# A change to a kernel

A Trainium2 kernel in Tile. Each change is traced through the code before it is run; then its result is given, and at the end why.

## The inputs

From the reference program:

~~~python
D_MODEL = 1024
BATCH = 1
SEQ = 512
DEPTH = 2
N_MIXERS = 4
RMS_EPS = 1e-6
LN_EPS = 1e-5
NEG_INF = -1e30
BIG = 1e9
D_FF = -(-8 * D_MODEL // (3 * 256)) * 256
CONV_WIDTH = 31
NSA_HEAD_DIM = 64
NSA_HEADS = D_MODEL // NSA_HEAD_DIM
NSA_KV_GROUPS = 4
NSA_CMP_BLOCK = 32
NSA_CMP_STRIDE = 16
NSA_SLC_BLOCK = 64
NSA_TOP_N = 16
NSA_LOCAL_BLOCKS = 2
NSA_WINDOW = 512
NSA_Q_CHUNK = 32
NSA_PROJ = NSA_HEADS * NSA_HEAD_DIM + 6 * NSA_KV_GROUPS * NSA_HEAD_DIM + 3 * NSA_HEADS
ROPE_THETA = 500000.0
ROPE_DIMS = NSA_HEAD_DIM // 4
S5_GROUP = 16
S5_STATE = 64
S5_N_GROUPS = D_MODEL // S5_GROUP
POOL_WINDOWS = (2, 4, 8, 16)
POOL_GROUP = D_MODEL // len(POOL_WINDOWS)
kernel_name = 'hybrid_conv_nsa_s5_pool_trunk'
~~~

The reference program's inputs, by name, type and shape:

~~~text
x: float32 [1, 512, 1024]
positions: int32 [512]
norm_mix: float32 [2, 1024]
norm_ffn: float32 [2, 1024]
ffn_w_in: float32 [2, 1024, 5632]
ffn_w_out: float32 [2, 2816, 1024]
conv_w_in: float32 [1, 1024, 2048]
conv_b_in: float32 [1, 2048]
conv_w_dw: float32 [1, 31, 1024]
conv_b_dw: float32 [1, 1024]
conv_ln_g: float32 [1, 1024]
conv_ln_b: float32 [1, 1024]
conv_w_out: float32 [1, 1024, 1024]
nsa_w_in: float32 [1, 1024, 2608]
nsa_q_gain: float32 [1, 64]
nsa_k_gain: float32 [1, 3, 64]
nsa_cmp_pos: float32 [1, 2, 32, 64]
nsa_cmp_w1: float32 [1, 2, 2048, 64]
nsa_cmp_b1: float32 [1, 2, 64]
nsa_cmp_w2: float32 [1, 2, 64, 64]
nsa_w_out: float32 [1, 1024, 1024]
s5_lam_re: float32 [0, 64, 64]
s5_lam_im: float32 [0, 64, 64]
s5_log_step: float32 [0, 64]
s5_b_re: float32 [0, 64, 64, 16]
s5_b_im: float32 [0, 64, 64, 16]
s5_c_re: float32 [0, 64, 16, 64]
s5_c_im: float32 [0, 64, 16, 64]
s5_d: float32 [0, 1024]
s5_w_glu: float32 [0, 1024, 2048]
s5_b_glu: float32 [0, 2048]
pool_w: float32 [0, 4, 256, 256]
pool_scale: float32 [0, 1024]
~~~

## The kernel

This version passes the check below. Parts that the changes do not touch are left out, as marked.

~~~python
import math
from contextlib import ExitStack
import numpy as np
import concourse.bass as bass
import concourse.tile as tile
from concourse import mybir
from concourse._compat import with_exitstack
F32 = mybir.dt.float32
F32R = mybir.dt.float32r
BF16 = mybir.dt.bfloat16
I32 = mybir.dt.int32
AF = mybir.ActivationFunctionType
ALU = mybir.AluOpType
AX = mybir.AxisListType
PSUM = bass.MemoryType.PSUM
P = 128
T = 512
D = 1024
NK = 8
FF = 2816
NF = 22
DH = 64
TAPS = 31
NCMP = 31
NEG = -1e30
RMS_EPS = 1e-6
LN_EPS = 1e-5
SCALE = DH ** -0.5
NGRP = 4
REP = 4
V_NM0, V_NF0, V_NM1, V_NF1 = 0, 8, 16, 24
V_BA, V_BG, V_BDW, V_LNG, V_LNB = 32, 40, 48, 56, 64
V_QG, V_QGP, V_KG, V_KGP = 72, 73, 74, 77
V_CB = 80
V_INVF, V_SGN, V_ISR, V_NISR = 82, 83, 84, 85
NVEC = 86
C_ID = 0
C_CADD = 128
C_CMUL = C_CADD + 256
NCST = C_CMUL + 128
N_MASK = 0
N_VM = 128
N_SEL = N_VM + 256
N_ST = N_SEL + 64
N_E = N_ST + 12
NNSA = N_E + 768
# ... lines 47 to 53 stand in the diff
TAB_K = 0
PRELOAD = True
SUM_V = (0, 3)
NSA_HOOKS = ("", "", "a", "b", "", "", "", "lc")
LOADQ = "sync"
FIN7 = 7
FINA = True
UF_BUFS = 3
BAND_BUFS = 3
BAND_V = (3,)
QV_ORDER = (0, 1, 2, 3, 4, 5, 6, 7, 8, 9)
MIDS = {4: ("k2",), 5: ("k3",), 6: ("k4",), 7: ("k5",)}
POSTS = {4: ("qy0", "m"), 5: ("o",), 7: ("n0",)}
VHOOKS = ((("qy1", "n1"), ("n2", "n3"), ("p", "p0", "p1")), (("p2",), (), ()))
LATE = ("p3",)
# ... lines 69 to 76 stand in the diff
PMB = 4
Q2B = 3
STB = 3
SCB = 1
WARMS = {3: 3, 6: 9, 7: 4, "t": 2, "m": 7, "r": 9}
EVAC_V = ((), (1, 3))
W_AT = (6, 12)
FFN_H = (5, 7)
STK_P = (0,)
OUT_N = 256
OHA = 4
OLAG = 0
SPLIT = {7: 2}
SHARE = {3: 8}
EH = 2
T1B = 1
QA_TAG = "qsq"
VW = (304, 256)
def _two_pi_pieces():
    rest, out = 2.0 * math.pi, []
    for _ in range(4):
        e = math.floor(math.log2(rest))
        q = 2.0 ** (e - 4)
        piece = math.floor(rest / q) * q
        out.append(piece)
        rest -= piece
    out.append(float(np.float32(rest)))
    return out
@with_exitstack
def trunk(ctx: ExitStack, tc: tile.TileContext, A, out):
    nc = tc.nc
    cst = ctx.enter_context(tc.tile_pool(name="cst", bufs=1))
    xp = ctx.enter_context(tc.tile_pool(name="xp", bufs=1))
    wp = ctx.enter_context(tc.tile_pool(name="wp", bufs=3))
# ... lines 111 to 114 left out
    def nm(s):
        cnt[0] += 1
        return f"{s}_{cnt[0]}"
    units = []
    def add(name, i, cols):
        units.append((A[name][i], cols))
# ... lines 121 to 155 left out
    def after(a, b):
        if b is not None:
            tc.add_manual_dep(a.ins, b.ins.name, mybir.DependencyInfo(
                mybir.DependencyClass.NoSync, mybir.DependencyReason.DATA), reason="order")
        return a
# ... lines 161 to 165 left out
        t = wp.tile([P, 1024], F32, tag="wr", name=f"wr{i}")
        nc.sync.dma_start(t[:, :cols], ap)
        raws[i] = t
    def w_hi(i):
# ... lines 170 to 173 left out
        hi = wp.tile([P, 1024], F32R, tag="wh", name=f"wh{i}", bufs=2)
        lo = wp.tile([P, 1024], F32R, tag="wl", name=f"wl{i}", bufs=2)
        after(nc.scalar.activation(hi[:, :cols], raws[i][:, :cols], AF.Copy), pin.get(AF))
        split[i] = (hi, lo)
    def w_lo(i=None):
        i = state["next"] if i is None else i
        if i in los or i >= len(units):
            return
        cols = units[i][1]
        hi, lo = split[i]
        after(nc.vector.tensor_tensor(lo[:, :cols], raws[i][:, :cols], hi[:, :cols], ALU.subtract), pin.get(ALU))
        los.add(i)
    def next_w(ahead=True):
        i = state["next"]
        w_hi(i)
        w_lo(i)
        state["next"] += 1
        if ahead:
            w_hi(i + 1)
        for k in range(i, i + 4):
            w_dma(k)
        return split[i]
    zb = cst.tile([P, T], BF16, name="zb")
    nc.vector.memset(zb, 0.0)
    if PRELOAD:
        dummy = cst.tile([P, 1], F32, name="dummy")
        nc.scalar.activation(dummy, zb[:, :1], AF.Copy)
    vec = cst.tile([P, NVEC], F32, name="vec")
    nc.sync.dma_start(vec, A["vec"])
    x = [xp.tile([P, T], F32, tag=f"x{m}", name=f"x{m}") for m in range(NK)]
    for m in range(NK):
        nc.sync.dma_start(x[m], A["xT"][m])
        if m in (0, 2, 4):
            w_dma(m // 2)
    npe = len(PE_CONV)
    cx0 = ExitStack()
# ... lines 210 to 219 stand in the diff
        return vec[:, col:col + n]
    ones1 = cst.tile([P, 1], F32, name="ones1")
    nc.gpsimd.memset(ones1, 1.0 / D)
    onesb = cst.tile([P, P], F32, name="onesb")
    nc.gpsimd.memset(onesb, 1.0 / D)
    halfpi = cst.tile([P, 1], F32, name="halfpi")
    nc.gpsimd.memset(halfpi, math.pi / 2)
    def mm3(ps, wh, wl, xh, xl, first, last):
        nc.tensor.matmul(ps, wh, xh, start=first, stop=False)
        nc.tensor.matmul(ps, wh, xl, start=False, stop=False)
        nc.tensor.matmul(ps, wl, xh, start=False, stop=last)
    def rsqrt(pool, a, rows, n, tag, eng=None):
        y = pool.tile([rows, n], F32, tag=tag + "y", name=nm("rsy"), bufs=1)
        t = pool.tile([rows, n], F32, tag=tag + "t", name=nm("rst"), bufs=1)
        nc.vector.tensor_scalar(t.bitcast(I32), a.bitcast(I32), 1, None, ALU.logical_shift_right)
        nc.vector.tensor_scalar(y.bitcast(I32), t.bitcast(I32), -1.0, float(0x5F3759DF), ALU.mult, ALU.add)
        for _ in range(3):
            if eng is nc.gpsimd:
                eng.tensor_tensor(t, y, y, ALU.mult)
                eng.tensor_tensor(t, t, a, ALU.mult)
                eng.tensor_scalar(t, t, -0.5, 1.5, ALU.mult, ALU.add)
                eng.tensor_tensor(y, y, t, ALU.mult)
                continue
            nc.vector.scalar_tensor_tensor(t, y, -0.5, y, ALU.mult, ALU.mult)
            nc.vector.tensor_tensor(t, t, a, ALU.mult)
            nc.vector.scalar_tensor_tensor(y, t, 1.5, y, ALU.add, ALU.mult)
        return y
    def warm(ps, n, behind=None):
        for _ in range(n):
            after(nc.tensor.matmul(ps, zb[:, :P], zb, start=True, stop=True), behind)
    hh, hl = [None] * NK, [None] * NK
    def split_x(m, gcol):
# ... lines 252 to 254 left out
        nc.scalar.activation(hh[m], x[m], AF.Copy, scale=g)
        nc.vector.scalar_tensor_tensor(hl[m], x[m], g, hh[m], ALU.mult, ALU.subtract)
    def sum_x(m, acc, eng=None, on_v=False):
# ... lines 258 to 260 left out
        else:
            nc.scalar.activation(sq, x[m], AF.Square)
# ... lines 263 to 272 left out
        ps = pool.tile([P, T], F32, tag=tag, name=nm("ssq"))
# ... lines 274 to 278 left out
    def norm_b(r, pool, tag):
        ps2 = pool.tile([P, T], F32, tag=tag, name=nm("rbc"))
        for t in range(4):
            nc.tensor.matmul(ps2[:, t * P:(t + 1) * P], r[:, t:t + 1].to_broadcast([P, P]), ident,
                             start=True, stop=True)
        R = tp.tile([P, T], F32, tag="Rb", name=nm("Rb"), bufs=1)
        nc.scalar.activation(R, ps2, AF.Copy)
        return R
    def proj_start(pool, tag, xh, xl, hooks=None, pre=None):
# ... lines 288 to 291 left out
        for i in range(4):
            wh, wl = next_w()
            for k2 in range(2):
                k = 2 * i + k2
                if pre and k + 1 < NK:
                    pre(k + 1)
                for m in range(4):
                    c = slice(k2 * T + m * P, k2 * T + (m + 1) * P)
                    mm3(pss[m], wh[:, c], wl[:, c], xh[k], xl[k], k == 0, k == NK - 1)
# ... lines 301 to 305 left out
    def proj_tile(pool, tag, xh=None, xl=None, mid=None):
        xh, xl = xh or hh, xl or hl
        ps = pool.tile([P, T], F32, tag=tag, name=nm("pp"))
        wh, wl = next_w()
        for k in range(NK):
            c = slice(k * P, (k + 1) * P)
            mm3(ps, wh[:, c], wl[:, c], xh[k], xl[k], k == 0, k == NK - 1)
# ... lines 313 to 317 left out
    def conv_module():
        acc = new_acc()
        with ExitStack() as cx:
            cp = cx.enter_context(tc.tile_pool(name="cp", bufs=1, side="right"))
            ct = cx.enter_context(tc.tile_pool(name="ct", bufs=2, side="right"))
            pa = cx.enter_context(tc.tile_pool(name="pa", bufs=1, space=PSUM))
            px = ExitStack()
            pm = px.enter_context(tc.tile_pool(name="pm", bufs=4, space=PSUM))
            pc = px.enter_context(tc.tile_pool(name="pc", bufs=2, space=PSUM))
            warm(pc.tile([P, T], F32, tag="pc", name="warm"), WARM0)
            u = [cp.tile([P, 32 + T], F32, tag=f"u{i}", name=f"u{i}") for i in range(NK)]
            for i in range(NK):
                nc.gpsimd.memset(u[i][:, :32], 0.0)
            vch = [t[:, 32:] for t in u]
            vt = [None] * NK
            band = {}
            def make_band(j, eng, late=False):
                t = cp.tile([P, 320, 16], F32, tag="bd", bufs=BAND_BUFS, name=f"bd{j}")
                b_ = eng.tensor_tensor(t, i16[:, None, :].to_broadcast([P, 320, 16]),
                                       wtab[:, j, :].unsqueeze(2).to_broadcast([P, 320, 16]), ALU.mult)
                if late:
                    tc.keep_in_program_order(b_)
                band[j] = t
            pend = [pm.tile([P, T], F32, tag="pm", name=nm("pp")) for _ in range(2)]
            for k in range(NK):
                split_x(k, V_NM0)
                if k % 2 == 0:
                    wh, wl = next_w()
                if k == TAB_K:
                    load_tables()
                for m in range(2):
                    c = slice(k % 2 * 256 + m * P, k % 2 * 256 + (m + 1) * P)
                    mm3(pend[m], wh[:, c], wl[:, c], hh[k], hl[k], k == 0, k == NK - 1)
                sum_x(k, acc, nc.gpsimd, k in SUM_V)
            for n in range(BAND_BUFS):
                if n in BAND_V:
                    with tc.high_priority(offset=BAND_OFF):
                        make_band(n, nc.vector)
                else:
                    make_band(n, nc.gpsimd, n == 0)
            R = norm_b(norm_a(acc, pa, "pa"), pa, "pa")
            last = {}
            def glu(i, pA, pG):
# ... lines 361 to 367 stand in the diff
                    ar, gr = (z.rearrange("p (t r) -> p t r", r=8) for z in (ar, gr))
                else:
                    dst = u[i][:, 32:]
                last["glu"] = nc.vector.scalar_tensor_tensor(dst, ar, v(V_BA + i), gr, ALU.add, ALU.mult)
            def wtap(i, j):
                return wdw[:, i * TAPS + j:i * TAPS + j + 1]
            def conv_dve(i):
                c = pc.tile([P, T], F32, tag="pc", name=f"cv{i}")
                nc.vector.tensor_scalar(c, u[i][:, 2:2 + T], wtap(i, 0), v(V_BDW + i), ALU.mult, ALU.add)
                for j in range(1, TAPS):
                    dst = vch[i] if j == TAPS - 1 else c
                    last["dve"] = nc.vector.scalar_tensor_tensor(dst, u[i][:, 2 + j:2 + j + T], wtap(i, j), c,
                                                                 ALU.mult, ALU.add)
                vt[i] = vch[i]
            def conv_share(i):
                c = sh["part", i] = pc.tile([P, T], F32, tag="pc", name=f"cs{i}")
                for j in range(TAPS - SHARE[i], TAPS):
                    first = j == TAPS - SHARE[i]
                    z = nc.vector.scalar_tensor_tensor(c, u[i][:, 2 + j:2 + j + T], wtap(i, j), sh["s"] if first else c,
                                                       ALU.mult, ALU.subtract if first else ALU.add)
                    if first:
                        after(z, last["dve"])
            def conv_pool(i):
                c = cp.tile([P, T], F32, tag=f"cq{i}", name=f"cq{i}")
                nc.gpsimd.tensor_scalar(c, u[i][:, 2:2 + T], wtap(i, 0), v(V_BDW + i), ALU.mult, ALU.add)
                for j in range(1, TAPS - SHARE.get(i, 0)):
                    t = ct.tile([P, T], F32, tag="ptap", bufs=3, name=nm("ptap"))
                    nc.scalar.activation(t, u[i][:, 2 + j:2 + j + T], AF.Copy, scale=wtap(i, j))
                    nc.gpsimd.tensor_tensor(c, c, t, ALU.add)
                vt[i] = c
            def views():
                z = tc.dram_tile([8, P, 64], F32, name=nm("swap"))
                return z.rearrange("r p t -> p r t"), z.rearrange("r (c g) t -> (r c) g t", g=8)
            def conv_pe_load(i):
                f = cp.tile([P, 8, 68], F32, tag="uf", bufs=UF_BUFS, name=f"uf{i}")
                nc.gpsimd.memset(f[:, :, :4], 0.0)
                chan, phase = views()
                nc.sync.dma_start(chan, u[i][:, 32:].rearrange("p (r t) -> p r t", r=8))
                nc.sync.dma_start(f[:, :, 4:], phase)
                return f
# ... lines 408 to 413 stand in the diff
                    for g in range(n):
                        for s in range(5):
                            for e in range(EH):
                                m = 8 // EH
                                b = (5 * (g0 + g) + s) * 8 + m * e
                                w = band[j][:, b:b + m, :].rearrange("p a b -> p (a b)")
                                last["conv"] = nc.tensor.matmul(
# ... lines 421 to 495 stand in the diff
                if i in PE_CONV:
                    ups[i] = conv_pe_load(i)
                else:
                    with tc.high_priority(offset=-100000):
                        (conv_dve if i in DVE_CONV else conv_pool)(i)
# ... lines 501 to 513 stand in the diff
            for i in range(1, NK):
                pA = proj_tile(pm, "pm")
                glu(i - 1, *pend)
                after_glu(i - 1)
                pG = proj_tile(pm, "pm")
                pend = (pA, pG)
                at(i)
            glu(NK - 1, *pend)
            after_glu(NK - 1)
            at(8)
            rs = ln_rows()
            px.close()
            po = cx.enter_context(tc.tile_pool(name="po", bufs=6, space=PSUM, reuse_waits="tile"))
            ah, al = [], []
            def ln_out(i):
                nc.vector.tensor_tensor(vch[i], vch[i], rs, ALU.mult)
                y = ct.tile([P, T], F32, tag="A", bufs=3, name=f"lny{i}")
                if i == 0:
                    box["a"] = [cp.tile([P, NK, T], F32R, tag="bd", bufs=BAND_BUFS, name=f"a{s}") for s in range(2)]
                h_, l_ = (z[:, i, :] for z in box["a"])
                for z in (h_, y):
                    nc.scalar.activation(z, vch[i], AF.Silu, scale=v(V_LNG + i), bias=v(V_LNB + i))
                nc.vector.tensor_tensor(l_, y, h_, ALU.subtract)
                ah.append(h_)
                al.append(l_)
            box = {}
            pss = proj_start(po, "po", ah, al, pre=ln_out)
            acc = new_acc()
            for m in range(NK):
                ps = pss[m] if m < 4 else proj_tile(po, "po", ah, al)
                nc.vector.tensor_tensor(x[m], x[m], ps, ALU.add)
                finish_x(m, V_NF0, acc, FINA and fin(m))
        return acc
    def ffn(acc, gnext):
        with ExitStack() as cx:
            fp = cx.enter_context(tc.tile_pool(name="fp", bufs=1, side="right", reuse_waits="tile"))
            ft = cx.enter_context(tc.tile_pool(name="ft", bufs=2, side="right", reuse_waits="tile"))
            pm = cx.enter_context(tc.tile_pool(name="fpm", bufs=6, space=PSUM, reuse_waits="tile"))
            pa = cx.enter_context(tc.tile_pool(name="fpa", bufs=2, space=PSUM, reuse_waits="tile"))
            box = {}
            def norm_1():
                box["r"] = norm_a(acc, pa, "pa")
            def norm_2():
                box["R"] = norm_b(box["r"], pa, "pa")
            pss = proj_start(pm, "pm", hh, hl, {FFN_H[0]: norm_1, FFN_H[1]: norm_2})
            R = box["R"]
            ah, al = [], []
            def act(f, pG, pU):
# ... lines 562 to 569 left out
                nc.scalar.activation(h_, y, AF.Copy)
                nc.vector.tensor_tensor(l_, y, h_, ALU.subtract)
# ... lines 572 to 575 left out
            for f in range(2, NF):
                pG = proj_tile(pm, "pm")
                pU = proj_tile(pm, "pm")
                act(f, pG, pU)
            acc = new_acc() if gnext is not None else None
            for m in range(NK):
                ps = pm.tile([P, T], F32, tag="pm", name=nm("fo"))
                for b, n in ((0, 8), (8, 8), (16, 6)):
                    wh, wl = next_w()
                    for k in range(n):
                        c = slice(k * P, (k + 1) * P)
# ... lines 587 to 591 left out
                else:
                    n = OUT_N if m == NK - 1 else T
# ... lines 594 to 597 left out
    def rope_tables():
# ... lines 599 to 601 left out
        nc.gpsimd.dma_start(pos, A["positions"].partition_broadcast(P))
# ... lines 603 to 616 left out
        nc.scalar.activation(cosT, n, AF.Sin, bias=halfpi, scale=-1.0)
# ... lines 618 to 620 left out
    def nsa(acc, cosT, sinT, gnext):
        cx = ExitStack()
        def pool(cxx, name, bufs, **kw):
            return cxx.enter_context(tc.tile_pool(name=name, bufs=bufs, **kw))
# ... lines 625 to 629 left out
        def consts(p):
            z = qk.tile([P, T], F32, tag="q2", name="cn", bufs=Q2B)
            nc.sync.dma_start(z[:, :256], A["cn"][:, N_VM:N_VM + 256])
            ez = [qk.tile([64, T], F32, tag=t, name=nm("cne"), bufs=b) for t, b in (("q2", Q2B), ("sc", 1))]
            for i in range(2):
                nc.sync.dma_start(ez[i][:, :384], A["cn"][:64, N_E + 384 * i:N_E + 384 * i + 384])
            sel = p.tile([P, 76], F32, name="sel")
            nc.sync.dma_start(sel, A["cn"][:, N_SEL:N_E])
            nc.sync.dma_start(mask[:, 384:], A["cn"][:, N_MASK:N_MASK + 128])
            er = p.tile([64, 6, P], F32R, name="er")
            def split_c():
                for i in range(2):
                    nc.scalar.activation(er[:, 3 * i:3 * i + 3], ez[i][:, :384].rearrange("p (a b) -> p a b", a=3), AF.Copy)
# ... lines 643 to 648 left out
        def qk_rs(C, ps, n, scale=1.0):
            p = C["p"]
            a = p.tile([P, T], F32, tag=QA_TAG, name=nm("qa"), bufs=SQB if QA_TAG == "qsq" else 1)
            nc.scalar.activation(a, ps, AF.Copy)
# ... lines 653 to 660 left out
            nc.vector.tensor_copy(y2[:, :, :, :n], y.rearrange("p (t n) -> p t n", t=4).unsqueeze(2)
                                  .to_broadcast([P, 4, 2, n]))
            py = p2.tile([P, T], F32, tag="p2", name=nm("qyt"))
            for t in range(4):
                nc.tensor.transpose(py[:64, t * P:(t + 1) * P], y2[:, t].rearrange("p a n -> p (a n)"), ident)
            ys = p.tile([64, T], F32R, tag="qys", name=nm("qys"), bufs=2)
            nc.scalar.activation(ys, py[:64], AF.Copy, scale=scale)
            nc.vector.scalar_tensor_tensor(ys[32:], py[32:64], scale, ys[32:], ALU.mult, ALU.subtract)
            return ys
        def qk_norm(C, q, c, y, dst, pp, tag):
            bc = pp.tile([P, T], F32, tag=tag, name=nm("bc"))
            after(nc.tensor.matmul(bc, C["er"][:, c, :], y, start=True, stop=True), pin.get("pe"))
# ... lines 673 to 686 left out
        def load_w1(c):
            t = ap_.tile([P, 2, 8, DH], F32, tag="w1v", name=f"w1_{c}", bufs=2)
            getattr(nc, LOADQ).dma_start(t, A["cw1"][c])
# ... lines 690 to 694 left out
        def loads():
            for c in (1, 0):
                load_w1(c)
                for par in range(2):
                    nc.gpsimd.dma_start(w2[par * 64:par * 64 + 64, c], A["cw2"][c])
# ... lines 700 to 705 left out
        def nsa_hooks():
            f = {"l": loads, "c": C["split"], "a": norm_1, "b": norm_2}
            hs = {}
            for i, z in enumerate(NSA_HOOKS):
# ... lines 710 to 716 left out
        def cmp_move(c):
            kb[c] = qk.tile([P, 8, 2, 66], F32, tag="S", name=f"kb{c}", bufs=STB)
            for par in range(2):
                nc.gpsimd.dma_start(kb[c][:, :, par, 64:], A["cpos"][:, c])
# ... lines 721 to 725 left out
        def post_1(q, gc):
            sq = kp.tile([P, T], F32, tag="qsq", name=nm("qsq"), bufs=SQB)
            nc.scalar.activation(sq, q, AF.Square)
            nc.scalar.activation(q, q, AF.Copy, scale=v(gc))
# ... lines 730 to 770 left out
        def k_move(c):
            k2s = []
            for par in range(2):
                hs = slice(par * 64, par * 64 + 64)
# ... lines 775 to 779 left out
        def k_stack(c):
# ... lines 781 to 783 left out
            for par in range(2):
                k2 = box["k2", c][par]
                hs = slice(par * 64, par * 64 + 64)
                tag = f"kst{c}" if par else f"ks{br}{a}"
                t = ap_.tile([P, T], F32R, tag=tag, name=nm("kst"))
                nc.scalar.activation(t, k2, AF.Copy)
                nc.vector.tensor_tensor(kl[hs], k2[hs], t[hs], ALU.subtract)
                kst[br, 2 * a + par] = t
        def cmp_mlp(c):
# ... lines 793 to 800 left out
            cb = kp.tile([P, 1], F32, name=f"cb{c}")
            nc.vector.tensor_tensor(cb, z[:, 64:65], v(V_CB + c), ALU.add)
            hv = hid[:, :, :31]
            nc.vector.tensor_scalar(hv, z[:, :64].rearrange("p (a n) -> p a n", a=2)[:, :, :31], cb, None, ALU.add)
# ... lines 805 to 808 left out
            nc.scalar.activation(t, t, AF.Tanh, scale=math.sqrt(2.0 / math.pi))
# ... lines 810 to 812 left out
        def cmp_out(c):
            hid = box["hid", c]
            for a in range(2):
                pks = [p2.tile([P, DH], F32, tag="p2", name=nm("pk")) for _ in range(1 + c)]
                if c == 0:
                    pk = pks[0]
                    for par in range(2):
                        hs = slice(par * 64, par * 64 + 64)
# ... lines 821 to 827 left out
                else:
                    h4 = kp.tile([P, 4, 32], F32, tag="h4", name=nm("h4"))
                    nc.vector.tensor_copy(h4, hid[:, a:a + 1, :].to_broadcast([P, 4, 32]))
                    for par in range(2):
                        hs = slice(par * 64, par * 64 + 64)
                        nc.tensor.matmul(pks[par], h4[hs].rearrange("p r n -> p (r n)"), w2[hs, 1, :],
                                         start=True, stop=True)
                    for jj in range(2):
# ... lines 836 to 839 left out
                        vch_ = ap_.tile([P, P], F32R, name=f"vch{a}{jj}")
                        vcl_ = ap_.tile([P, P], F32R, name=f"vcl{a}{jj}")
                        nc.scalar.activation(vch_, vm, AF.Copy)
                        nc.vector.tensor_tensor(vcl_, vm, vch_, ALU.subtract)
# ... lines 844 to 846 left out
        def q_pair(p):
            a = p // 2
            sc = qk.tile([P, 4, 2, 64], F32, tag="sc", name=nm("sc"), bufs=1)
            def move(jj):
                q = oT[2 * p + jj]
                box["q2", jj] = []
                for par in range(2):
                    hs = slice(par * 64, par * 64 + 64)
# ... lines 855 to 858 left out
            def stacks(jj):
                j = 2 * p + jj
                S2 = qk.tile([P, 1088], F32R, tag="S", name=nm("St"), bufs=STB)
                for par in range(2):
                    ls = slice(64 - par * 64, 128 - par * 64)
# ... lines 864 to 867 left out
                    else:
                        nc.scalar.activation(S, q2, AF.Copy)
                    nc.vector.tensor_tensor(S[ls], q2[ls], S[ls], ALU.subtract)
                    qst[j, par] = S
            def scores(jj):
# ... lines 873 to 876 left out
                nc.vector.scalar_tensor_tensor(
                    sc[:, :, jj, :], ps, -1.0,
                    cc[:, C_CADD:C_CADD + 256].rearrange("p (t n) -> p t n", t=4), ALU.mult, ALU.add)
            def soft_a():
                s3 = sc.rearrange("p t j (h n) -> p (t j h) n", h=2)
                m = qk.tile([P, 16], F32, tag="cm", name=nm("cm"), bufs=2)
                nc.vector.tensor_reduce(m, s3, AX.X, ALU.max)
                nc.vector.tensor_tensor(s3, s3, m.unsqueeze(2).to_broadcast([P, 16, 32]), ALU.subtract)
                sf = sc.rearrange("p t j n -> p (t j n)")
                nc.scalar.activation(sf, sf, AF.Exp)
            def soft_b():
                s3 = sc.rearrange("p t j (h n) -> p (t j h) n", h=2)
                s5 = sc.rearrange("p t j (h n) -> p t (j h) n", h=2)
                nc.vector.tensor_tensor(
                    s5, s5, cc[:, C_CMUL:C_CMUL + 128].rearrange("p (t n) -> p t n", t=4)
                    .unsqueeze(2).to_broadcast([P, 4, 4, 32]), ALU.mult)
                l = qk.tile([P, 16], F32, tag="cl", name=nm("cl"), bufs=2)
                nc.vector.tensor_reduce(l, s3, AX.X, ALU.add)
                nc.vector.tensor_scalar(l, l, 0.5, None, ALU.max)
                nc.vector.reciprocal(l, l)
                r0 = 2 * (p % 2)
                gv = gates[:, :, 8 * a:8 * a + 8].rearrange("p t (h r) -> p t r h", h=2)[:, :, r0:r0 + 2, :]
                lv = l.rearrange("p (t j h) -> p t j h", t=4, j=2)
                nc.vector.tensor_tensor(lv, lv, gv, ALU.mult)
                nc.vector.tensor_tensor(s3, s3, l.unsqueeze(2).to_broadcast([P, 16, 32]), ALU.mult)
            def trans():
                pt = pmt[0].tile([P, T], F32, tag=pmt[1], name=nm("pct"))
                for t in range(4):
                    nc.tensor.transpose(pt[:, t * P:(t + 1) * P], sc[:, t].rearrange("p j n -> p (j n)"), ident)
                ph = q3.tile([P, T], F32R, tag="pch", name=nm("pch"))
                pl = q3.tile([P, T], F32R, tag="pcl", name=nm("pcl"))
                nc.scalar.activation(ph, pt, AF.Copy)
                nc.vector.tensor_tensor(pl, pt, ph, ALU.subtract)
                pcT[p] = (ph, pl)
# ... lines 911 to 917 left out
        for c in range(2, 6):
# ... lines 919 to 927 left out
            elif c == 5:
                cmp_out(1)
        ps = proj_tile(px, "px")
# ... lines 931 to 933 left out
        ps = proj_tile(px, "px")
# ... lines 935 to 942 left out
        def v_mm(wn, pst, k0, n, w):
            wh, wl = wn
            for t in range(4):
                for k in range(k0, k0 + n):
                    c = slice((k - k0) * w, (k - k0 + 1) * w)
                    tk = slice(t * P, (t + 1) * P)
                    nc.tensor.matmul(pst[t], hh[k][:, tk], wh[:, c], start=k == 0, stop=False)
                    nc.tensor.matmul(pst[t], hh[k][:, tk], wl[:, c], start=False, stop=False)
                    nc.tensor.matmul(pst[t], hl[k][:, tk], wh[:, c], start=False, stop=k == NK - 1)
        def v_evac(hf, pst):
            br = 1 + hf
            z = vf[br] = ap_.tile([P, 4, 256], F32, tag="w1v", name=f"v{br}", bufs=2)
            for t in range(4):
                ps = pst[t]
# ... lines 957 to 959 left out
                else:
                    nc.scalar.activation(z[:, t], ps[:, :256], AF.Copy, scale=r1)
                if hf == 0:
                    nc.scalar.activation(gates[:, t], ps[:, 256:], AF.Copy, scale=nrt[:, t:t + 1])
# ... lines 964 to 985 left out
        def v_half(hf, *hooks):
            w = VW[hf]
            pst = [px.tile([P, w], F32, tag="px", name=nm("pv")) for _ in range(4)]
            for i, (k0, n) in enumerate(((0, 3), (3, 3), (6, 2))):
                wn = next_w(hf == 0 or i < 2)
                v_mm(wn, pst, k0, n, w)
                run(*hooks[i])
            v_evac(hf, pst)
        def sigm():
            g2 = gates.rearrange("p a b -> p (a b)")
            nc.vector.tensor_scalar(g2, g2, 80.0, None, ALU.min)
            nc.scalar.activation(g2, g2, AF.Exp)
            nc.vector.tensor_scalar(g2, g2, 1.0, None, ALU.add)
            nc.vector.reciprocal(g2, g2)
        last = 1
        for z in QV_ORDER[2:]:
            if z < 8:
                ps = proj_tile(px, "px", mid=lambda z=z: run(*MIDS.get(z, ())))
                if last is not None:
                    q_post(last)
                run(f"q{z}", *POSTS.get(z, ()))
                q_evac(z, ps)
                last = z
            else:
                if last is not None:
                    q_post(last)
                    last = None
# ... lines 1013 to 1021 left out
        pm = pool(ax, "apm", 1, space=PSUM, **rw)
# ... lines 1023 to 1027 left out
            U["P"] = q3.tile([P, 1280], F32, tag="Pm", name=nm("Pm"), bufs=PMB)
# ... lines 1029 to 1031 left out
        def scores(U, t):
# ... lines 1033 to 1037 left out
            lo = slice(par * 64, par * 64 + 64)
            w = P * (t + 1)
            n = max(w, 256)
            tq = slice(t * P, (t + 1) * P)
# ... lines 1042 to 1047 left out
            at_[AF] = nc.scalar.activation(Pt, Pt, AF.Exp, bias=mx, scale=-1.0, accum_out=sm)
# ... lines 1049 to 1059 left out
        def flip(U, kc):
            n = T - P * kc
            pt = p2.tile([P, T], F32, tag="p2", name=nm("T"))
            for t in range(kc, 4):
                o = offs(t) + P * kc
                nc.tensor.transpose(pt[:, (t - kc) * P:(t - kc + 1) * P], U["P"][:, o:o + P], ident)
# ... lines 1066 to 1068 left out
            else:
                nc.scalar.activation(U[kc], pt[:, :n], AF.Copy)
        ob, at_ = {}, {}
        def values(Us, kc):
            j, br = Us[0]["j"], Us[0]["br"]
            a = j // 4
            if br == 1 and kc == 3:
                ob["o"] = p2.tile([P, T], F32, tag="O", name=nm("O"), bufs=1)
                ph, pl = pcT[j // 2]
                ch, cl = vcb[a, j % 2]
                mm3(ob["o"], ch, cl, ph, pl, True, False)
            o = ob["o"]
            last = br == 2 and kc == 0
            for par in range(2):
                g = slice((2 * a + par) * DH, (2 * a + par + 1) * DH)
                nc.tensor.matmul(o[par * 64:par * 64 + 64, P * kc:], vf[br][:, kc, g], Us[par][kc], start=False,
                                 stop=last)
            if last:
                z = op.tile([P, T], F32, tag=f"o{j}", name=nm("o"))
                nc.scalar.activation(z, o, AF.Copy)
                oT[j] = z
        pmt[:] = pm, "pm"
# ... lines 1091 to 1129 left out
        def split_o(pl):
# ... lines 1131 to 1133 left out
            nc.scalar.activation(h_, oT[j], AF.Copy)
            nc.vector.tensor_tensor(l_, oT[j], h_, ALU.subtract)
# ... lines 1136 to 1164 left out
        with ExitStack() as sx:
# ... lines 1166 to 1168 left out
            while len(oh) < NK:
                split_o(ohp)
            for m in range(NK):
# ... lines 1172 to 1181 left out
        return tc.manual_schedule(engines={getattr(nc, e).engine for e in MAN[k]} if MAN[k] else None)
    with man("conv"):
        acc = conv_module()
    cx0.close()
    cosT, sinT = rope_tables()
    with man("ffn"):
        acc = ffn(acc, V_NM1)
    with man("nsa"):
        acc = nsa(acc, cosT, sinT, V_NF1)
    with man("ffn"):
        ffn(acc, None)
    hx[0].close()
def _constants():
    c = np.zeros((P, NCST), np.float32)
    z = np.zeros((P, NNSA), np.float32)
    p = np.arange(P)
    c[:, C_ID:C_ID + 128] = np.eye(P)
    z[:, N_MASK:N_MASK + 128] = np.where(p[None, :] > p[:, None], -NEG, 0.0)
    for i in range(2):
        for k in range(2):
            z[i * 64:(i + 1) * 64, N_SEL + k * 32 + 2 * k + i] = 1.0 / DH
        for k in range(6):
            z[32 * (k % 4) + 2 * (k // 4) + i, N_ST + 2 * k + i] = 1.0
            for b in (0, 32):
                z[b + 2 * k + i, N_E + k * 128 + i * 64:N_E + k * 128 + (i + 1) * 64] = 1.0
    n = np.arange(32)
    for t in range(4):
        tok = t * P + p
        ok = (16 * n[None, :] + 31 <= tok[:, None]) & (n[None, :] < NCMP)
        c[:, C_CADD + 64 * t:C_CADD + 64 * t + 64] = np.tile(np.where(ok, 0.0, NEG), (1, 2))
        c[:, C_CMUL + 32 * t:C_CMUL + 32 * t + 32] = ok
    for jj in range(2):
# ... lines 1214 to 1220 stand in the diff
    o["xT"] = f["x"][0].T.reshape(NK, P, T)
    o["positions"] = f["positions"]
    def cols(v):
        return v.reshape(-1, P).T
    vec = np.zeros((P, NVEC), np.float32)
    for base, v in ((V_NM0, f["norm_mix"][0]), (V_NF0, f["norm_ffn"][0]), (V_NM1, f["norm_mix"][1]),
                    (V_NF1, f["norm_ffn"][1]), (V_BA, f["conv_b_in"][0][:D]), (V_BG, f["conv_b_in"][0][D:]),
                    (V_BDW, f["conv_b_dw"][0]), (V_LNG, f["conv_ln_g"][0]), (V_LNB, f["conv_ln_b"][0])):
        vec[:, base:base + 8] = cols(v)
    swap = np.arange(DH)
    swap[:8], swap[8:16] = np.arange(8, 16), np.arange(8)
    def dup(v):
        return np.concatenate([v, v])
    qg, kg = f["nsa_q_gain"][0], f["nsa_k_gain"][0]
    vec[:, V_QG], vec[:, V_QGP] = dup(qg), dup(qg[swap])
    for b in range(3):
        vec[:, V_KG + b], vec[:, V_KGP + b] = dup(kg[b]), dup(kg[b][swap])
    for c in range(2):
        vec[:, V_CB + c] = dup(f["nsa_cmp_b1"][0, c])
    inv = np.float32(500000.0) ** (-np.arange(8, dtype=np.float32) / np.float32(8))
    d = np.arange(DH)
    vec[:, V_INVF] = dup(np.where(d < 16, inv[d % 8], 0.0))
    vec[:, V_SGN] = dup(np.where(d < 8, -1.0, np.where(d < 16, 1.0, 0.0)))
# ... lines 1244 to 1250 stand in the diff
    for n, i in enumerate(PE_CONV):
        w = wdw[:, i * P:(i + 1) * P].reshape(TAPS, 16, 8)
        for ph in range(8):
            for s in range(5):
                for r in range(8):
                    lag = 8 * s + r - ph
                    if 0 <= lag < TAPS:
                        wt[ph, :, n, :, s, r] = w[TAPS - 1 - lag]
    o["wtab"] = wt.reshape(P, len(PE_CONV), 320)
    def start_units(w):
        return w.reshape(4, 2, P, T).transpose(0, 2, 1, 3).reshape(4, P, 1024)
    def tiles(w):
        n = w.shape[1] // P
        return w.reshape(NK, P, n, P).transpose(2, 1, 0, 3).reshape(n, P, 1024)
    def pairs(w, half):
        n = half // P
        w = w.reshape(w.shape[0], 2, n, P).transpose(0, 2, 1, 3)
        return w.reshape(w.shape[0], 2 * half)
    cw = pairs(f["conv_w_in"][0], D)
    o["cw_s"] = cw[:, :256].reshape(4, 2, P, 256).transpose(0, 2, 1, 3).reshape(4, P, 512)
    o["cw_in"] = tiles(cw[:, 256:])
    co = f["conv_w_out"][0]
    o["cw_os"], o["cw_o"] = start_units(co[:, :T]), tiles(co[:, T:])
    fs, fi, o8, o6 = [], [], [], []
    for l in range(2):
        w = pairs(f["ffn_w_in"][l], FF)
        fs.append(start_units(w[:, :T]))
        fi.append(tiles(w[:, T:]))
        w = f["ffn_w_out"][l].reshape(NF, P, NK, P).transpose(2, 1, 0, 3)
        o8.append(w[:, :, :16].reshape(NK, P, 2, 1024).transpose(0, 2, 1, 3).reshape(16, P, 1024))
        o6.append(w[:, :, 16:].reshape(NK, P, 768))
    o["fw_s"], o["fw_in"] = np.concatenate(fs), np.concatenate(fi)
    o["fw_o8"], o["fw_o6"] = np.concatenate(o8), np.concatenate(o6)
    w = f["nsa_w_in"][0]
    kv = [[w[:, 1024 + b * 512 + c * 256:1024 + b * 512 + (c + 1) * 256] for c in range(2)] for b in range(3)]
    o["nw_s"] = start_units(np.concatenate([kv[0][0], kv[0][1]], 1))
    o["nw_k"] = tiles(np.concatenate([kv[1][0], kv[2][0]], 1))
    gt = w[:, 2560:]
    for hf in range(2):
        z = kv[1 + hf][1] if hf else np.concatenate([kv[1][1], gt], 1)
        z = z.reshape(NK, P, VW[hf]).transpose(1, 0, 2)
        o[f"nw_v{hf}a"] = np.stack([z[:, 0:3].reshape(P, -1), z[:, 3:6].reshape(P, -1)])
        o[f"nw_v{hf}b"] = z[:, 6:].reshape(1, P, -1)
    heads = [(2 * a + par) * 4 + r for a in range(2) for r in range(4) for par in range(2)]
    o["nw_q"] = tiles(np.concatenate([w[:, h * DH:(h + 1) * DH] for h in heads], 1))
    wo = f["nsa_w_out"][0]
    o["nw_o"] = np.concatenate([wo[h * DH:(h + 1) * DH] for h in heads], 0)
    o["nw_o"] = tiles(o["nw_o"])
    o["cw1"] = f["nsa_cmp_w1"][0].reshape(2, 2, 8, P, DH).transpose(0, 3, 1, 2, 4)
    o["cw2"] = f["nsa_cmp_w2"][0]
    o["cpos"] = f["nsa_cmp_pos"][0].reshape(2, 2, 8, P).transpose(3, 0, 2, 1)
    return {k: np.ascontiguousarray(x) for k, x in o.items()}
def kernel(**inputs):
# ... lines 1304 to 1307 left out
    aps = {k: nc.dram_tensor(k, a.shape, mybir.dt.from_np(a.dtype), kind="ExternalInput").ap()
           for k, a in arrays.items()}
    out = nc.dram_tensor("outT", (NK, P, T), F32, kind="ExternalOutput").ap()
# ... lines 1311 to 1313 left out
    got = np.asarray(r.results[0]["outT"])
    return np.ascontiguousarray(got.reshape(D, T).T).reshape(1, T, D)
~~~

## The check

Each version is built for the chip and then run in the instruction-level simulator with its race detector on. The run must end, and the outputs must be finite and agree with the reference within bounds. A version can fail by a data race, a semaphore race, a deadlock, NaN or inf, wrong values, a read of memory that it has not written, or a refusal by the build. The simulator fills memory that was never written with NaN and refuses most reads of bytes that still belong to an earlier tile. Tile gives a tile its slot at its first write; tiles of one tag take their slots in the order in which the code first writes them, while other ready work may be reordered; a deadlock over slots is found when the kernel is built.

## Change 1, to the kernel above

~~~diff
--- before.py
+++ after.py
@@ -47,7 +47,7 @@
 DVE_CONV = (0, 2)
 POOL_CONV = (1, 3)
 PE_CONV = (4, 5, 6, 7)
-LN_ORDER = (0, 1, 2, 4, 5, 3, 6, 7)
+LN_ORDER = (0, 1, 2, 3)
 WARM = 6
 WARM0 = 10
 MAN = {}
@@ -69,8 +69,13 @@
 LATE_AT = (0, 1, 2)
 TAIL = ((), (), ())
 BAND_OFF = -100000
-N8 = ("n0", "m0", "n1", "m1", "n2", "m2", "n3", "m3", "n4", "m4", "n5", "m5", "n6", "m6", "n7", "m7")
-CONV_AT = {6: ("c4",), 7: ("s",), 8: ("d3", "c5", "c6", "c7") + N8}
+CONV_AT = {5: ("s",), 6: ("c4",), 7: ("g0",),
+           8: ("d3", "w", "c5", "c6", "g1", "c7", "n0", "n1", "n2", "m0", "m1", "n3", "m2", "m3", "t", "g2", "g3")}
+AR_B = 1
+NB_V = ()
+nln = len(LN_ORDER)
+PH_B = 48
+NPH = PH_B + 32
 LN_PER = 1
 FLIP_V = (1,)
 SQB = 5
@@ -210,10 +215,11 @@
     cb = cx0.enter_context(tc.tile_pool(name="cb", bufs=1, side="right"))
     wtab = cb.tile([P, npe, 320], F32, name="wtab")
     i16 = cb.tile([P, 16], F32, name="i16")
+    ph = cb.tile([P, NPH], F32, name="ph")
     wdw = cb.tile([P, NK * TAPS], F32, name="wdw")
     cc = cst.tile([P, NCST], F32, name="cc")
     def load_tables():
-        for t, n in ((i16, "i16"), (cc, "cc"), (wtab, "wtab"), (wdw, "wdw")):
+        for t, n in ((i16, "i16"), (cc, "cc"), (wtab, "wtab"), (wdw, "wdw"), (ph, "ph")):
             nc.sync.dma_start(t, A[n])
     ident = cc[:, C_ID:C_ID + 128]
     def v(col, n=1):
@@ -361,7 +367,7 @@
                 gr = ct.tile([P, T], F32, tag="A", bufs=3, name=f"gr{i}")
                 nc.vector.tensor_tensor(gr, pG, R, ALU.mult)
                 last["glu_act"] = nc.scalar.activation(gr, gr, AF.Sigmoid, bias=v(V_BG + i))
-                ar = ct.tile([P, T], F32, tag="B", bufs=2, name=f"ar{i}")
+                ar = ct.tile([P, T], F32, tag="B", bufs=AR_B, name=f"ar{i}")
                 nc.vector.tensor_tensor(ar, pA, R, ALU.mult)
                 if i in PE_CONV:
                     dst = u[i][:, 32:].rearrange("p (r t) -> p t r", r=8)
@@ -408,6 +414,10 @@
             def conv_pe(j, i, f):
                 ce = f[:, :, 4:]
                 chan, phase = views()
+                nb = cp.tile([P, 8, 64], F32, tag="c", bufs=2, name=f"nb{i}")
+                (nc.vector if i in NB_V else nc.gpsimd).tensor_tensor(
+                    nb, ph[:, PH_B + 8 * j:PH_B + 8 * j + 8].unsqueeze(2).to_broadcast([P, 8, 64]),
+                    sh["sp"][:, None, :].to_broadcast([P, 8, 64]), ALU.subtract)
                 n = SPLIT.get(i, 8)
                 for g0 in range(0, 8, n):
                     ps = pm.tile([P, n, 64], F32, tag="pm", name=f"cpe{i}")
@@ -421,75 +431,97 @@
                                     ps[e * 64:e * 64 + 16 * m, g, :], w, f[:, g0 + g, 4 - s:68 - s],
                                     start=s == 0, stop=s == 4)
                     gs = slice(g0, g0 + n)
-                    nc.scalar.activation(ce[:, gs], ps, AF.Copy)
+                    nc.vector.tensor_tensor(ce[:, gs], ps, nb[:, gs], ALU.add)
                     nc.sync.dma_start(phase[:, gs], ce[:, gs])
+                    nc.scalar.activation(nb[:, gs], ce[:, gs], AF.Square)
                 if j + BAND_BUFS < npe:
                     make_band(j + BAND_BUFS, nc.vector if j + BAND_BUFS in BAND_V else nc.gpsimd)
-                c = cp.tile([P, 8, 64], F32, tag="c", bufs=2, name=f"c{i}")
-                nc.sync.dma_start(c, chan)
-                vt[i] = c
+                vt[i] = u[i][:, 32:].rearrange("p (r t) -> p r t", r=8)
+                nc.sync.dma_start(vt[i], chan)
+                sh["g", i] = ce, nb, n
             sh = {}
-            def ln_shift(chs):
+            def by_phase(z):
+                return z.rearrange("p (t r) -> p r t", r=8)
+            def ln_shift(i):
                 ps = pa.tile([P, T], F32, tag="pa", name="shift")
-                for n, i in enumerate(chs):
-                    nc.tensor.matmul(ps, onesb, vt[i], start=n == 0, stop=n == len(chs) - 1)
+                nc.tensor.matmul(ps, onesb, vt[i], start=True, stop=True)
                 s = ct.tile([P, T], F32, tag="s", name="s", bufs=1)
-                nc.scalar.activation(s, ps, AF.Copy, scale=float(D / (128 * len(chs))))
-                sh["s"] = s
-            def ln_stat(i, n):
-                s = sh["s"]
-                if i in PE_CONV:
-                    z = nc.vector.scalar_tensor_tensor(
-                        vch[i].rearrange("p (t r) -> p t r", r=8), vt[i].rearrange("p r t -> p t r"), v(V_BDW + i),
-                        s.rearrange("p (t r) -> p t r", r=8), ALU.add, ALU.subtract)
-                elif i in SHARE:
+                nc.scalar.activation(s, ps, AF.Copy, scale=float(D / 128))
+                s2 = ct.tile([16, 8, 64], F32, tag="ptap", name="s2", bufs=3)
+                nc.scalar.activation(s2, by_phase(ps[:16]), AF.Copy, scale=float(D / 128))
+                z = tc.dram_tile([8, 16, 64], F32, name=nm("swap"))
+                nc.sync.dma_start(z.rearrange("r c t -> c r t"), s2)
+                sp = cp.tile([P, 64], F32, name="sp")
+                nc.sync.dma_start(sp, z.rearrange("r c t -> (r c) t"))
+                sh["s"], sh["sp"] = s, sp
+            def ln_stat(i):
+                if i in SHARE:
                     z = nc.vector.tensor_tensor(vch[i], vt[i], sh["part", i], ALU.add)
                 else:
-                    z = nc.vector.tensor_tensor(vch[i], vt[i], s, ALU.subtract)
+                    z = nc.vector.tensor_tensor(vch[i], vt[i], sh["s"], ALU.subtract)
                 after(z, last["glu"])
                 q = ct.tile([P, T], F32, tag="A", name=f"lsq{i}", bufs=3)
                 z = nc.scalar.activation(q, vch[i], AF.Square)
                 after(z, last["glu_act"])
                 return q
-            def ln_sum(i, n, q):
+            def ln_sum(n, q):
                 if n == 0:
                     sh["ps"] = pa.tile([P, T], F32, tag="pst", name="lnst", bufs=1)
-                for e, z in enumerate((vch[i], q)):
+                for e, z in enumerate((vch[LN_ORDER[n]], q)):
                     r0 = 64 * (n % 2) + 32 * e
-                    z = nc.tensor.matmul(sh["ps"][r0:r0 + 32], onesb[:, :32], z, start=n < 2, stop=n >= NK - 2)
-                    last["sum", n, e] = after(z, last["conv"])
-                if n == 0:
-                    sh["w"] = pc.tile([P, T], F32, tag="pc", name="warm")
-                if n in WARMS:
-                    warm(sh["w"], WARMS[n], last["sum", n, 1])
+                    z = nc.tensor.matmul(sh["ps"][r0:r0 + 32], onesb[:, :32], z, start=n < 2, stop=n >= nln - 2)
+                    last["pe"] = after(z, last["conv"])
+            def ph_sum(j):
+                if j == 0:
+                    sh["G"] = pm.tile([P, 8, 64], F32, tag="pm", name="lng")
+                ce, q, n = sh["g", PE_CONV[j]]
+                for g0 in range(0, 8, n):
+                    gs = slice(g0, g0 + n)
+                    for e, z in enumerate((ce, q)):
+                        r0 = 64 * (j % 2) + 32 * e
+                        z = nc.tensor.matmul(sh["G"][r0:r0 + 32, gs], ph[:, :32], z[:, gs], start=j < 2,
+                                             stop=j >= npe - 2 and g0 + n == 8)
+                        last["pe"] = after(z, last["conv"])
+            def ln_tok():
+                rows = ct.tile([P, 8, 64], F32, tag="ptap", name="rows", bufs=3)
+                nc.scalar.activation(rows, by_phase(sh["ps"]), AF.Copy)
+                ps = pm.tile([P, 4, 2, 2, 32], F32, tag="pm", name="lnrt")
+                for b in range(4):
+                    w = nc.tensor.transpose(ps[:, b].rearrange("p a b c -> p (a b c)"),
+                                            rows[:, 2 * b:2 * b + 2].rearrange("p a t -> p (a t)"), ident)
+                last["pe"] = w
+                st = sh["st"] = ct.tile([P, 2, 4], F32, name="st4", bufs=1)
+                nc.vector.tensor_reduce(st, ps[:, :, :, :, 0].rearrange("p t h e -> p e t h"), AX.X, ALU.add)
             def ln_rows():
-                rows = ct.tile([P, T], F32, tag="ptap", name="rows", bufs=3)
-                nc.scalar.activation(rows, sh["ps"], AF.Copy)
-                ps = pm.tile([P, 4, 2, 2, 32], F32, tag="pm", name="lnrt")
-                for t in range(4):
-                    w = nc.tensor.transpose(ps[:, t].rearrange("p a b c -> p (a b c)"), rows[:, t * P:(t + 1) * P],
-                                            ident)
+                red = ct.tile([P, 64], F32, name="red", bufs=1)
+                nc.vector.tensor_reduce(red, sh["G"].rearrange("p g t -> p t g"), AX.X, ALU.add)
+                ps = pa.tile([P, 8], F32, tag="pst", name="lnpt", bufs=1)
+                for o in range(2):
+                    w = nc.tensor.matmul(ps[64 * o:64 * o + 64], red, ph[:, 32 + 8 * o:40 + 8 * o], start=True, stop=True)
                 warm(sh["w"], WARMS["t"], w)
-                st = ct.tile([P, 2, 4], F32, name="st4", bufs=1)
-                nc.vector.tensor_reduce(st, ps[:, :, :, :, 0].rearrange("p t h e -> p e t h"), AX.X, ALU.add)
+                st = sh["st"]
+                nc.vector.tensor_tensor(st, st, ps.rearrange("p (e b) -> p e b", e=2), ALU.add)
                 mean, msq = st[:, 0], st[:, 1]
                 var = ct.tile([P, 4], F32, name="var4", bufs=1)
                 nc.vector.scalar_tensor_tensor(var, mean, -1.0, mean, ALU.mult, ALU.mult)
                 nc.vector.tensor_tensor(var, var, msq, ALU.add)
                 nc.vector.tensor_scalar(var, var, 0.0, LN_EPS, ALU.max, ALU.add)
                 rs = rsqrt(ct, var, P, 4, "lnr")
-                out = []
                 for z in (mean, rs):
                     pb = (pm if z is mean else pa).tile([P, T], F32, tag="pm" if z is mean else "pa", name=nm("lnb"))
-                    for t in range(4):
-                        w = nc.tensor.matmul(pb[:, t * P:(t + 1) * P], z[:, t:t + 1].to_broadcast([P, P]), ident,
-                                             start=True, stop=True)
+                    for b in range(4):
+                        w = nc.tensor.matmul(by_phase(pb)[:, 2 * b:2 * b + 2], z[:, b:b + 1].to_broadcast([P, P]),
+                                             ident.rearrange("p (a t) -> p a t", a=2), start=True, stop=True)
                     warm(sh["w"], WARMS["m" if z is mean else "r"], w)
                     if z is mean:
                         mb = ct.tile([P, T], F32, tag="s", name="mb", bufs=1)
                         nc.scalar.activation(mb, pb, AF.Copy)
                         for i in range(NK):
-                            nc.gpsimd.tensor_tensor(vch[i], vch[i], mb, ALU.subtract)
+                            if i in PE_CONV:
+                                vch[i] = cp.tile([P, T], F32, tag="c", bufs=2, name=f"c{i}")
+                                nc.gpsimd.tensor_tensor(by_phase(vch[i]), vt[i], by_phase(mb), ALU.subtract)
+                            else:
+                                nc.gpsimd.tensor_tensor(vch[i], vch[i], mb, ALU.subtract)
                 return pb
             ups = {}
             def after_glu(i):
@@ -501,13 +533,21 @@
             def at(i):
                 for z in CONV_AT.get(i, ()):
                     if z == "s":
-                        ln_shift(LN_ORDER[:1])
+                        ln_shift(LN_ORDER[0])
+                    elif z == "t":
+                        ln_tok()
+                    elif z == "w":
+                        sh["w"] = pc.tile([P, T], F32, tag="pc", name="warm")
+                    elif z[0] == "w":
+                        warm(sh["w"], int(z[1:]), last["pe"])
                     elif z[0] == "d":
                         conv_share(int(z[1:]))
                     elif z[0] == "n":
-                        sh[z] = ln_stat(LN_ORDER[int(z[1:])], int(z[1:]))
+                        sh[z] = ln_stat(LN_ORDER[int(z[1:])])
                     elif z[0] == "m":
-                        ln_sum(LN_ORDER[int(z[1:])], int(z[1:]), sh["n" + z[1:]])
+                        ln_sum(int(z[1:]), sh["n" + z[1:]])
+                    elif z[0] == "g":
+                        ph_sum(int(z[1:]))
                     else:
                         c = int(z[1:])
                         conv_pe(PE_CONV.index(c), c, ups[c])
@@ -1214,7 +1254,13 @@
         for par in range(2):
             r0 = jj * 64 + par * 32
             z[r0:r0 + 32, N_VM + jj * 128 + par * 64:N_VM + jj * 128 + par * 64 + 64] = 1.0
-    return c, z, np.tile(np.eye(16, dtype=np.float32), (8, 1))
+    ph = np.zeros((P, NPH), np.float32)
+    ph[p, p // 16] = 1.0 / D
+    for h in range(2):
+        for e in range(2):
+            for r in range(8):
+                ph[64 * h + 32 * e + r, 32 + 8 * (r % 2) + 4 * e + r // 2] = 1.0
+    return c, z, np.tile(np.eye(16, dtype=np.float32), (8, 1)), ph
 def _layout(a):
     f = {k: np.asarray(a[k]) for k in a}
     o = {}
@@ -1244,7 +1290,10 @@
     vec[:, V_ISR] = dup((d < 16) * 1.0)
     vec[:, V_NISR] = dup((d >= 16) * 1.0)
     o["vec"] = vec
-    o["cc"], o["cn"], o["i16"] = _constants()
+    o["cc"], o["cn"], o["i16"], o["ph"] = _constants()
+    bdw = f["conv_b_dw"][0].reshape(NK, 16, 8)
+    for n, i in enumerate(PE_CONV):
+        o["ph"][:, PH_B + 8 * n:PH_B + 8 * n + 8] = np.tile(bdw[i], (8, 1))
     wdw = f["conv_w_dw"][0]
     o["wdw"] = wdw.reshape(TAPS, NK, P).transpose(2, 1, 0).reshape(P, NK * TAPS)
     wt = np.zeros((8, 16, len(PE_CONV), 8, 5, 8), np.float32)
~~~

### Trace

1. The diff, hunk by hunk.
 - Constants: `LN_ORDER` shrinks to (0,1,2,3). `CONV_AT` moves "s" to 5 and adds codes g, t, w. `AR_B=1`, `nln=4`, `PH_B=48`, `NPH=80`.
 - `ph` [128,80] joins pool `cb` and `load_tables`.
 - `glu`: tag "B" drops from 2 slots to 1.
 - `conv_pe`: new `nb` in tag "c" (2 slots). Evacuation becomes a Vector add, then a Square into `nb`. The DMA back now lands in `u[i]`.
 - `ln_shift`: adds `s2` (tag "ptap"), a DRAM swap and `sp`.
 - `ln_stat` and `ln_sum` cover four tiles. `ph_sum` accumulates into `G` (tag "pm"). `ln_tok` and `ln_rows` split the old rows code, and `c4..c7` are made in `ln_rows` in tag "c".
 - `at` dispatches the codes. `_constants` and `_layout` build `ph`.

2. Values: shift layout. `by_phase` maps token t*8+r to [r,t]. `ln_shift` gives every row of `s` the same value, the mean of tile 0 (1/1024 × 1024/128). `s2` is [16,8,64], the DRAM tile is [8,16,64], and `sp` on partition r*16+c holds s[t*8+r]. `ce` comes from `phase`, "(r c) g t", the same partition. The bias `bdw.reshape(NK,16,8)` tiled 8 times gives partition r*16+c, column g, which is channel c*8+g. So `ce` = conv + bias − s, as the removed `ln_stat` branch computed.

3. Are those bytes written before being read? `ph` is filled by DMA in `load_tables` at k=0. `sp` is filled at `at(5)` in code order, and the first `nb` is at `at(6)`. `vt[0]` exists, since `after_glu(0)` runs `conv_dve(0)`. `sh["s"]` precedes `conv_share(3)` at 8. Closed by code order together with Tile's dependencies.

4. `G`: trips j=0..3. j=0 writes rows 0–31 and 32–63, start=True, 512 columns. j=1 writes rows 64–95 and 96–127, start=True. j=2 adds to rows 0–63. j=3 has n=2 (`SPLIT`), four column groups onto rows 64–127, no start, stop on the last. Could one start clear another's bits? The Trainium skill's PSUM page puts the cleared region at one bank by the quadrants written; the four starts have four distinct quadrants. Later j=2 and j=3 find bits set on all columns. All 128 rows are written, because lhsT `ph[:, :32]` has 32 columns (8 nonzero, 24 zeros).

5. Fold. `red[p,t]` sums G over g. `ph[64h+32e+r, 32+8(r%2)+4e+r//2]=1`, so `ps[64o+t, 4e+b]` is the sum for token 8t+2b+o. `ln_tok` transposes `rows[:, 2b:2b+2]`, giving partition a*64+t and column 64h+32e; reducing h yields `st[a*64+t, e, b]`, the same token. The add matches, with one PSUM input. The two matmuls into `lnpt` write rows 0–63 and 64–127, so neither's start meets the other's quadrants. The broadcast back writes `by_phase(pb)[:, 2b:2b+2]` from ident viewed (a t): token 8t+2b+a. Its four starts clear bits, not data, and nothing accumulates there.

6. Totals. Tiles 0–3 contribute through `onesb` (1/1024), tiles 4–7 through `ph` (1/1024), all shifted by the same s. `nln - 2 = 2`, so starts are n=0,1 and stops n=2,3. Tile 3 gets `vt + part`, whose first tap subtracts s.

7. Tag "c": nb4, nb5, nb6, nb7, c4, c5, c6, c7, two slots. nb6 waits for g0's read of nb4; g0 is at 7. nb7 waits for g1, which stands before "c7" in code. c4 and c5 wait for g2 and g3. Does c6 hang? It needs c4 freed, and c4's last readers are `ln_out(4)`, written later in code. `ln_out(4)` needs c4, `rs`, and slots of "A" and "bd"; none depends on c6 or c7. GpSimd would stall at c6 until Vector and ScalarE finish channel 4, then continue; proj k=6 comes after. Nothing on GpSimd behind c6 is needed by `ln_out(4)`: subtractions 0–5 precede it. No cycle.

8. Tag "ptap", 3 slots: s2's first write follows those of all taps of `conv_pool(1)` and `conv_pool(3)`. nb on GpSimd needs sp, hence all but at most two of those taps' adds, which are also on GpSimd. Could nb be queued ahead of the taps? It depends on s2, which gets its slot only once at most two tap tiles still hold theirs, so a dependency-respecting order puts all but at most two of the taps' adds first. Slow, yet acyclic. `conv_pool(3)` itself needs only u[3], `wdw`, `vec` and slots.

9. Tag "pm", 4 slots: at i=6, pA6, pG6, cpe4, pA7; pG7 follows `glu(6)`. G takes one through `ln_rows`. At 8, G leaves three for cpe5, cpe6 and four cpe7 tiles. A third cpe7 tile needs cpe6 evacuated, which needs nb6, freed by g0; a fourth needs nb7, freed by g1, which comes after c6's matmuls only. lnrt and the mean follow. PE's extra edge `after(z, last["conv"])` points backwards in code.

10. Tag "uf", 3 slots: uf7 needs uf4, now read by g0 at `at(7)`; `after_glu(7)` comes afterwards. "A", 3 slots: lsq0–2 fill it, and lsq3 waits for m0, written before n3. "pc": cv0, cv2, cs3, warm, two slots; the last is first written in `ln_rows`, after n2 and n3 have read the others. "pst": lnpt waits for `rows`, read in `ln_tok`. "B" at one slot merely serializes.

11. Rewrites in place. `vt[i]` by DMA overwrites u[i], earlier read by `conv_pe_load`'s DMA; Tile sees write after read on one tile. DRAM `phase` writes precede the `chan` read on one dram tile. Square overwrites `nb[:, gs]` after the add read it. `ce[:, gs]` is written after that group's matmuls; other groups read other g.

12. Legality. GpSimd's nb and the c subtractions touch SBUF only. Vector's add takes one PSUM input, 4-byte. Strided fp32 matmul output stays in one bank. All starts are at partitions 0, 32, 64 or 96. PSUM banks: 2+4+2=8, unchanged. SBUF: +320 `ph`, +256 `sp`, +256 `red`, −2048 from "B", net smaller. Local `ph` in `trans`, `values` and `_layout` shadows without harm.

13. Forecast: no fault followed to an end. The riskiest access is c6's first write waiting on `ln_out(4)`, closed by that reader's independence of c6. Residual risk lies in left-out lines and in the scheduling of the s2/nb chain. The version should pass.

Verdict before the run: it passes the check (chance of passing: 81 in 100).

### Result

The version passed the check.

## Why change 1 passed

A near version deadlocked:

~~~text
DeadlockException: Deadlock detected!
Tile uf7_1149 (needed by I-1150, InstMemset from kernel.py::409) is waiting for a slot of tag 'uf' of pool 'cp' (bufs=3); all of that tag's slots are held by uf4_858, uf5_943, uf6_1107.
Tile wh20_1609 (needed by I-1611, InstActivation from kernel.py::181) is waiting for a slot of tag 'wh' of pool 'wp' (bufs=2); all of that tag's slots are held by wh18_1113, wh19_1569.
Tile wr23_1652 (needed by I-1653, InstDMACopy from kernel.py::172) is waiting for a slot of tag 'wr' of pool 'wp' (bufs=3); all of that tag's slots are held by wr20_1116, wr21_1572, wr22_1612.
[cut]
~~~

From that version to this one:

~~~diff
--- before.py
+++ after.py
@@ -70,6 +70,6 @@
 TAIL = ((), (), ())
 BAND_OFF = -100000
-N8 = ("w", "n0", "n1", "n2", "n3", "m0", "m1", "m2", "m3", "t", "g0", "g1", "g2", "g3")
-CONV_AT = {5: ("s",), 6: ("c4",), 8: ("d3", "c5", "c6", "c7") + N8}
+CONV_AT = {5: ("s",), 6: ("c4",), 7: ("g0",),
+           8: ("d3", "w", "c5", "c6", "g1", "c7", "n0", "n1", "n2", "m0", "m1", "n3", "m2", "m3", "t", "g2", "g3")}
 AR_B = 1
 NB_V = ()
@@ -419,5 +419,4 @@
                     nb, ph[:, PH_B + 8 * j:PH_B + 8 * j + 8].unsqueeze(2).to_broadcast([P, 8, 64]),
                     sh["sp"][:, None, :].to_broadcast([P, 8, 64]), ALU.subtract)
-                q = ct.tile([P, 8, 64], F32, tag="A", bufs=3, name=f"cq{i}")
                 n = SPLIT.get(i, 8)
                 for g0 in range(0, 8, n):
@@ -435,10 +434,10 @@
                     nc.vector.tensor_tensor(ce[:, gs], ps, nb[:, gs], ALU.add)
                     nc.sync.dma_start(phase[:, gs], ce[:, gs])
-                    nc.scalar.activation(q[:, gs], ce[:, gs], AF.Square)
+                    nc.scalar.activation(nb[:, gs], ce[:, gs], AF.Square)
                 if j + BAND_BUFS < npe:
                     make_band(j + BAND_BUFS, nc.vector if j + BAND_BUFS in BAND_V else nc.gpsimd)
                 vt[i] = u[i][:, 32:].rearrange("p (r t) -> p r t", r=8)
                 nc.sync.dma_start(vt[i], chan)
-                sh["g", i] = ce, q, n
+                sh["g", i] = ce, nb, n
             sh = {}
             def by_phase(z):
~~~

The place most likely to break is tag "uf" of pool "cp", three slots for four tiles. `ph_sum` keeps `ce`, a view of `f`, so uf4 stays held until `g0` has read it.

In the near version `g0` came after "c7" in `CONV_AT[8]`. `conv_pe_load(7)` runs in `after_glu(7)`, before `at(8)`. Its memset of uf7 needed uf4's slot, while `after(z, last["conv"])` put `g0`'s matmuls behind channel 7's conv matmul, which reads uf7. uf7 therefore waited on `g0`, and `g0` on uf7. The message names this wait: uf7_1149, needed by the memset I-1150, with uf4_858, uf5_943 and uf6_1107 holding the slots. The "wh" and "wr" waits in it are likely knock-on stalls.

The passing version has `7: ("g0",)`. At that point `last["conv"]` is channel 4's matmul, so `g0` needs nothing of uf7 and frees uf4 before the memset needs it.

The deciding rule is a tile's slot being freed only after its last access, here `g0`'s read of uf4; it is Tile's, and the message shows the slots still held. The edge comes from the code. Tile finds this at build time, so no program reached a chip.

The trace in hindsight. Step 10 decided it: "uf7 needs uf4, now read by g0 at `at(7)`". Step 9 adds that the `last["conv"]` edge points backwards; together these close the near version's cycle.

Step 10 is false on "pc". "after n2 and n3 have read the others" does not hold: `conv_dve` sets `vt[i] = vch[i]`, so n2 reads `u[2]`, and cv2's last reader is the final tap of `conv_dve(2)`. Only cs3 is read by n3. The list "cv0, cv2, cs3, warm" also omits the opening `WARM0` tile: five tiles, not four. The conclusion stands.

The pass settles that steps 7 to 9 contain no slot cycle at build. Steps 8 and 12 rest on printed lines; part of `ln_out`'s surroundings is left out but was not relied on.

To carry over. When a change adds a later reader to a tile in a rotating tag, check that this reader, with every manual order edge placed on it, can run before the tile that reuses its slot is first written.
